# A change to a kernel

A Trainium2 kernel in raw Bass. Each change is traced through the code before it is run; then its result is given, and at the end why.

## The inputs

From the reference program:

~~~python
D_MODEL = 1024
BATCH = 1
SEQ = 512
DEPTH = 2
CHUNK = 64
Q_BLOCK = 128
EPS = 1e-6
ROPE_THETA = 10000.0
CONV_DIM = D_MODEL
CONV_W = 3
SSD_HEADS = 16
SSD_HEAD_DIM = 64
SSD_DIM = SSD_HEADS * SSD_HEAD_DIM
SSD_GROUPS = 2
SSD_STATE = 64
SSD_CONV_W = 4
SSD_CONV_DIM = SSD_DIM + 2 * SSD_GROUPS * SSD_STATE
IN_EVEN = 3 * CONV_DIM + SSD_DIM + SSD_CONV_DIM + SSD_HEADS
MIX_EVEN = CONV_DIM + SSD_DIM
DIFF_HEADS = 8
DIFF_HEAD_DIM = 64
D_FF = 2816
N_EXPERTS = 8
TOP_K = 2
MOE_BLOCK = 128
N_EVEN = (DEPTH + 1) // 2
N_ODD = DEPTH // 2
kernel_name = "hybrid_conv_ssd_diffattn_moe_trunk"
~~~

The reference program's inputs, by name, type and shape:

~~~text
x: float32 [1, 512, 1024]
even_norm_mix: float32 [1, 1024]
even_w_in: float32 [1, 1024, 5392]
even_conv_w: float32 [1, 3, 1024]
ssd_conv_w: float32 [1, 4, 1280]
ssd_conv_b: float32 [1, 1280]
ssd_dt_bias: float32 [1, 16]
ssd_a_log: float32 [1, 16]
ssd_d: float32 [1, 16]
ssd_norm_g: float32 [1, 1024]
even_w_out: float32 [1, 2048, 1024]
even_norm_ffn: float32 [1, 1024]
ffn_w_gate: float32 [1, 1024, 2816]
ffn_w_up: float32 [1, 1024, 2816]
ffn_w_down: float32 [1, 2816, 1024]
odd_norm_mix: float32 [1, 1024]
attn_w_qkv: float32 [1, 1024, 3072]
attn_q_norm: float32 [1, 64]
attn_k_norm: float32 [1, 64]
attn_lambda_q1: float32 [1, 64]
attn_lambda_k1: float32 [1, 64]
attn_lambda_q2: float32 [1, 64]
attn_lambda_k2: float32 [1, 64]
attn_sub_norm: float32 [1, 128]
attn_w_o: float32 [1, 1024, 1024]
odd_norm_ffn: float32 [1, 1024]
moe_w_router: float32 [1, 1024, 8]
moe_w_gate: float32 [1, 8, 1024, 2816]
moe_w_up: float32 [1, 8, 1024, 2816]
moe_w_down: float32 [1, 8, 2816, 1024]
~~~

## The kernel

This version passes the check below. Parts that the changes do not touch are left out, as marked.

~~~python
import math
import numpy as np
import concourse.bass as bass
from concourse import mybir
F32 = mybir.dt.float32
F32R = mybir.dt.float32r
I32 = mybir.dt.int32
U32 = mybir.dt.uint32
ALU = mybir.AluOpType
ACT = mybir.ActivationFunctionType
AX = mybir.AxisListType
P = 128
D = 1024
SEQ = 512
NT = SEQ // P
KD = D // P
EPS = 1e-6
SSD_HEADS, SSD_HD, SSD_N = 16, 64, 64
GROUP_HEADS = SSD_HEADS // 2
XBC_TILES = (D + 4 * SSD_N) // P
COL_CG, COL_HV, COL_Z, COL_XBC = D, 2 * D, 3 * D, 4 * D
COL_END = 4 * D + XBC_TILES * P + SSD_HEADS
# ... lines 23 to 28 left out
FT = FF // P
HALF_FT = FT // 2
HALF_UNITS = (HALF_FT + 1) // 2
E = 8
CAP = 160
MAXPASS = (2 * SEQ + E * (CAP - 1)) // CAP
# ... lines 35 to 39 left out
HL_SLOTS = 4
AHEAD = 3
UNIT = KD * P
U_XBC = 0
U_DT = U_XBC + XBC_TILES
U_Z = U_DT + 1
U_A = U_Z + 8
U_OUT = U_A + 3 * KD
U_FF = U_OUT + 16
FF_HALF = 2 * HALF_FT + 2 * HALF_UNITS
U_QKV = U_FF + 2 * FF_HALF
U_WO = U_QKV + 24
N_UNITS = U_WO + 8
G_Z, G_OUT, G_DOWN, G_QKV, G_WO = 0, 2, 4, 8, 14
R_CONV, R_SCONV, R_SBIAS = 0, 3 * KD, 3 * KD + 4 * XBC_TILES
N_ROWS = R_SBIAS + XBC_TILES
def build_trunk(nc, t, y_dram, h_slots):
    base = (nc.sbuf_base + 63) // 64 * 64
    top = nc.sbuf_usable_end
    def place(name, shape, dtype, offset):
        n = int(np.prod(shape[1:])) * 4
        assert base + offset + n <= top, (name, base + offset + n - top)
        return nc.alloc_sbuf_tensor_at(name, shape, dtype, offset=base + offset), offset + n
    K4 = 4096
    x_sb, o = place("x_sb", [P, NT, D], F32, 0)
    act_a_hi, o = place("act_a_hi", [P, KD, SEQ], F32R, o)
    act_a_lo, o_b = place("act_a_lo", [P, KD, SEQ], F32R, o)
    act_b_hi, o = place("act_b_hi", [P, KD, SEQ], F32R, o_b)
    act_b_lo, o = place("act_b_lo", [P, KD, SEQ], F32R, o)
    raw, o = place("raw", [P, RAW_SLOTS, UNIT], F32, o)
    w_hi, o = place("w_hi", [P, HL_SLOTS, UNIT], F32R, o)
    w_lo, o = place("w_lo", [P, HL_SLOTS, UNIT], F32R, o)
    gain, o = place("gain", [P, D], F32, o)
    htmp, o = place("htmp", [P, D], F32, o)
    ident, o = place("ident", [P, P], F32, o)
# ... lines 75 to 78 left out
    small, o = place("small", [P, 64], F32, o)
    stat, o = place("stat", [P, 64], F32, o)
    scratch = o
    xbcT, o = place("xbcT", [P, XBC_TILES, SEQ], F32, scratch)
    zs, o = place("zs", [P, NT, D], F32, o)
    xs, o = place("xs", [P, D], F32, o)
    b_tok, o = place("b_tok", [P, P], F32, o)
    xdt, o = place("xdt", [P, D], F32, o)
    xw, o = place("xw", [P, D], F32, o)
# ... lines 88 to 90 left out
    state, o = place("state", [P, 512], F32, o)
    es, o = place("es", [P, 48], F32, o)
    dts, o = place("dts", [P, 8, NT * SSD_HEADS], F32, o)
    o_conv = o
    conv_in, o = place("conv_in", [P, 520], F32, o_conv)
    conv_acc, cg_sb = htmp[:, 0:SEQ], htmp[:, SEQ:2 * SEQ]
    o_xs = scratch + XBC_TILES * SEQ * 4 + NT * D * 4
    xbc_in, o2 = place("xbc_in", [P, 2, 516], F32, o_xs)
# ... lines 99 to 104 stand in the diff
    ff_val, o = place("ff_val", [P, 2, SEQ], F32, o)
    q_tok, o = place("q_tok", [P, NT, D], F32, scratch)
    k_tok, o = place("k_tok", [P, NT, D], F32, o)
    v_tok, o = place("v_tok", [P, NT, D], F32, o)
    trig, o = place("trig", [P, NT, 2, 32], F32, o)
    rot_c, o = place("rot_c", [P, 2, NT, HD], F32, o)
    rot_s, o = place("rot_s", [P, 2, NT, HD], F32, o)
    att_small, o = place("att_small", [P, 8 * HD], F32, o)
    head_ss, o = place("head_ss", [P, 64], F32, o)
    rot_tmp, o = place("rot_tmp", [P, SEQ], F32, o_b)
    rot_sum, o = place("rot_sum", [P, SEQ], F32, o)
    sq_tmp, o = place("sq_tmp", [P, SEQ], F32, o)
    qT, o = place("qT", [P, KD, SEQ], F32, SEQ * NT * 4 * 2)
    kT, o = place("kT", [P, KD, SEQ], F32, o)
    probs, o = place("probs", [P, 2, 2, SEQ], F32, scratch)
    diff, o = place("diff", [P, 2, SEQ], F32, o)
    diffT, o = place("diffT", [P, 2, SEQ], F32, o)
    soft, o3 = place("soft", [P, 2, 8], F32, scratch + 64 * 1024 // 1)
    o_tok, o = place("o_tok", [P, NT, D], F32, scratch + NT * D * 4)
    ps = nc.alloc_psum_tensor("ps", [P, 8, 512], F32)
    def flat(ap):
        return ap.bitcast(F32)
    sems = {}
    def sem(name):
        sems[name] = nc.alloc_semaphore(name)
# ... lines 130 to 136 stand in the diff
    rows_turned, cols_ready = sem("rows_turned"), sem("cols_ready")
    sq_done, rms_done, h_ready = sem("sq_done"), sem("rms_done"), sem("h_ready")
    turned, hi_ev, lo_ev = sem("turned"), sem("hi_ev"), sem("lo_ev")
    xbc_evac, xbc_conv, xbc_silu = sem("xbc_evac"), sem("xbc_conv"), sem("xbc_silu")
    dt_evac, dt_turned, dt_abs, dt_exp, dt_ready = (sem("dt_evac"), sem("dt_turned"), sem("dt_abs"),
                                                    sem("dt_exp"), sem("dt_ready"))
    z_evac = sem("z_evac")
    cg_evac, cghv_ready, bg_used, ya_hi, ya_lo = (sem("cg_evac"), sem("cghv_ready"), sem("bg_used"),
# ... lines 145 to 149 left out
    dx_ready, y_evac, y_sq, y_rms = sem("dx_ready"), sem("y_evac"), sem("y_sq"), sem("y_rms")
    acc_evac, v_evac = sem("acc_evac"), sem("v_evac")
    ff_silu, ff_mul, ff_hi_done, ff_lo_done = sem("ff_silu"), sem("ff_mul"), sem("ff_hi_done"), sem("ff_lo_done")
# ... lines 153 to 168 left out
    units = [feature_unit(w_in, COL_XBC + P * f) for f in range(XBC_TILES)]
# ... lines 170 to 173 left out
    for half in range(2):
        units += [feature_unit(w, P * f) for f in range(half * HALF_FT, (half + 1) * HALF_FT)
                  for w in (w_gate, w_up)]
        units += [token_unit(w_down, half * HALF_FT + 2 * k, 512 * g, min(2, HALF_FT - 2 * k))
# ... lines 178 to 185 left out
    for s, at in enumerate((scratch, scratch + 24576, NT * D * 4, NT * D * 4 + 24576)):
        wg, o = place(f"w_gate{s}", [P, KD, 2 * P], F32, at)
        wu, o = place(f"w_up{s}", [P, KD, 2 * P], F32, o)
        wd, o = place(f"w_down{s}", [P, 2, D], F32, o)
        w_slots.append((wg, wu, wd))
    assert o <= NT * D * 4 * 4
    w_in = [sem(f"w_in{s}") for s in range(WSLOTS)]
    moe_in, set_up = sem("moe_in"), sem("set_up")
    w_router, o = place("w_router", [P, KD, E], F32, scratch + 57344)
# ... lines 195 to 198 left out
    assert o <= scratch + 65536
    iota_e, iota_w = rt[:, 272:280], rt[:, 280:296]
    def load_expert_round(sp, e, r):
        wg, wu, wd = w_slots[r % WSLOTS]
        c = slice(2 * P * r, 2 * P * (r + 1))
        for dst, src in ((wg, t["moe_w_gate"][0][e, :, c]), (wu, t["moe_w_up"][0][e, :, c]),
                         (wd, t["moe_w_down"][0][e, c, :])):
            sp.dma_start(dst[:], src.rearrange("(k p) n -> p k n", p=P)).then_inc(w_in[r % WSLOTS], 16)
    block = nc.Block()
    block.__enter__()
    @block.sync
    def _(sp):
# ... lines 211 to 217 stand in the diff
        for i, name in enumerate(("ssd_dt_bias", "ssd_a_log", "ssd_d")):
            sp.dma_start(small[:, 16 * i:16 * i + 16], t[name][0].partition_broadcast(P)).then_inc(small_in, 16)
        def load(u):
            src, (k, n) = units[u]
            if u >= RAW_SLOTS:
                sp.wait_ge(lo_done, u - RAW_SLOTS + 1)
            sp.dma_start(raw[:, u % RAW_SLOTS, 0:k * n].rearrange("p (k n) -> p k n", k=k),
                         src).then_inc(unit_in[u % RAW_SLOTS], 16)
        def load_gain(k):
            sp.wait_ge(h_ready, NT * k)
            sp.dma_start(gain[:], gains[k][0].partition_broadcast(P)).then_inc(gain_in, 16)
        zero_blocks = [(rows, r) for r in range(0, y_dram.shape[0], P) for rows in (y_dram, h_slots)]
        for u in range(N_UNITS):
            load(u)
            if U_XBC + 5 <= u:
                if u == U_XBC + 5:
                    sp.wait_ge(zero_ready, 1)
                for rows, r in zero_blocks[2 * (u - U_XBC - 5):2 * (u - U_XBC - 4)]:
                    m = min(P, rows.shape[0] - r)
                    sp.dma_start(rows[r:r + m, :], mix[0:m, 0:D // P, :].rearrange("p a b -> p (a b)")
# ... lines 238 to 240 left out
            if u == U_OUT + 8:
                load_gain(2)
            if u == U_FF + 8:
                load_gain(3)
            if u == U_FF + 2 * FF_HALF - 6:
# ... lines 246 to 251 left out
                sp.dma_start(small[:, 63:64], t["attn_sub_norm"].rearrange("o d -> d o")).then_inc(att_in, 16)
                sp.dma_start(w_router[:], t["moe_w_router"][0].rearrange("(k p) e -> p k e", p=P)).then_inc(moe_in, 16)
        load_gain(4)
        sp.wait_ge(turned, 40)
# ... lines 256 to 258 left out
    def _(pe):
        def begin_unit(u):
            pe.wait_ge(lo_done, u + 1)
        def feature_out(u, bank, xh, xl):
            begin_unit(u)
            s = u % HL_SLOTS
            for k in range(KD):
                wh, wl = w_hi[:, s, k * P:(k + 1) * P], w_lo[:, s, k * P:(k + 1) * P]
                pe.matmul(ps[:, bank, :], wh, xh[:, k, :], start=(k == 0), stop=False)
# ... lines 268 to 276 stand in the diff
                    for k in range(2 * i, min(2 * i + 2, depth)):
                        xh, xl = source(k, tt)
                        c = (k - 2 * i) * 512
                        wh, wl = w_hi[:, s, c:c + 512], w_lo[:, s, c:c + 512]
                        pe.matmul(ps[:, b0 + tt, :], xh, wh, start=(k == 0), stop=False)
                        pe.matmul(ps[:, b0 + tt, :], xh, wl, start=False, stop=False)
                        last = pe.matmul(ps[:, b0 + tt, :], xl, wh, start=False, stop=(k == depth - 1))
# ... lines 284 to 309 stand in the diff
        for tt in range(NT):
            mm = pe.transpose(ps[:, 5, tt * P:(tt + 1) * P], dt_rows[:, tt * P:(tt + 1) * P], ident[:])
        mm.then_inc(dt_turned, 1)
        pe.wait_ge(xbc_evac, XBC_TILES)
        token_out(G_Z, U_Z, KD, of(act_a_hi, act_a_lo))
        pe.wait_ge(dt_abs, 1)
        token_out(G_Z + 1, U_Z + 4, KD, of(act_a_hi, act_a_lo))
        def ssd_first(c):
            ts = slice(c * P, (c + 1) * P)
            if c >= 1:
                pe.wait_ge(y_evac, c)
                pe.wait_ge(state_ready, c)
            else:
                pe.wait_ge(xbc_silu, XBC_TILES)
                pe.wait_ge(z_evac, 2 * NT)
                pe.wait_ge(dt_ready, 1)
            for f in range(KD):
                pe.transpose(ps[:, 3 + f // 4, (f % 4) * P:(f % 4 + 1) * P], xbcT[:, f, ts], ident[:])
            pe.transpose(ps[:, 5, 0:P], xbcT[:, KD, ts], ident[:]).then_inc(xs_turned, 1)
# ... lines 329 to 332 left out
            for g in range(2):
                r = slice(64 * g, 64 * g + 64)
                pe.drain()
                mm = pe.matmul(ps[:, 5, 192 + P * g:192 + P * g + P], xbcT[r, KD, ts], xbcT[r, KD + 1, ts],
                               start=True, stop=True)
            mm.then_inc(ssd_small, 1)
# ... lines 339 to 346 left out
        def ssd_second(c):
            ts = slice(c * P, (c + 1) * P)
# ... lines 349 to 356 left out
            if c >= 1:
                for g in range(2):
                    r = slice(64 * g, 64 * g + 64)
                    mm = pe.matmul(ps[:, 6 + g, :], xbcT[r, KD + 1, ts], state[r, :], start=True, stop=True)
            if c < NT - 1:
                pe.wait_ge(es_ready, c + 1)
                for g in range(2):
                    r = slice(64 * g, 64 * g + 64)
                    mm = pe.matmul(ps[r, 5, :], b_tok[:, r], xw[:, 512 * g:512 * g + 512], start=True, stop=True)
            mm.then_inc(ssd_out, 1)
        for a in range(KD):
# ... lines 368 to 371 left out
            feature_out(U_A + 3 * a, 0, act_a_hi, act_a_lo)
            if a % 2:
                decay_sums(a // 2, 2)
            if a >= 1:
                pe.wait_ge(cghv_ready, a)
            feature_out(U_A + 3 * a + 1, 1, act_a_hi, act_a_lo)
            if a % 2:
                decay_sums(a // 2, 3)
            if a >= 1:
# ... lines 381 to 406 stand in the diff
            token_out(G_DOWN + 2 * half, u0 + 2 * HALF_FT, HALF_FT, of(ff_hi, ff_lo))
            if half:
# ... lines 409 to 417 stand in the diff
        pe.wait_ge(qk_ready, 16)
        pe.wait_ge(acc_evac, 40)
        pe.wait_ge(v_evac, 8)
        for i, source in enumerate((q_tok, k_tok)):
            for pair in range(PAIRS):
                n = 8 * i + pair
                if n >= 4:
                    pe.wait_ge(qk_evac, n - 3)
                for tt in range(NT):
                    mm = pe.transpose(ps[:, n % 4, tt * P:(tt + 1) * P],
                                      source[:, tt, pair * P:(pair + 1) * P], ident[:])
                mm.then_inc(qk_turned, 1)
# ... lines 430 to 432 left out
        for n in range(N + 3):
            if n < N:
# ... lines 435 to 438 left out
                for m in range(2):
                    r = slice(64 * m, 64 * m + 64)
                    b = 2 * (n % 2) + m
                    pe.matmul(ps[:, b, 0:w], qT[r, pair, i * P:(i + 1) * P], kT[r, pair, 0:w],
                              start=True, stop=False, skip_group_check=True)
                    mm = pe.matmul(ps[:, b, w - 64:w], att_small[r, 0:P], att_small[r, P:P + 64],
                                   start=False, stop=True, skip_group_check=True)
                mm.then_inc(scores_done, 1)
            if 2 <= n < N + 2:
# ... lines 448 to 451 left out
                for b in range(i + 1):
                    mm = pe.transpose(ps[:, 4 + n % 2, b * P:(b + 1) * P],
                                      diff[:, n % 2, b * P:(b + 1) * P], ident[:])
                mm.then_inc(diff_turned, 1)
            if n >= 3:
                pair, i = items[n - 3]
                pe.wait_ge(diffT_ready, n - 2)
                if n >= 5:
                    pe.wait_ge(heads_evac, n - 4)
                for b in range(i + 1):
# ... lines 462 to 470 stand in the diff
    def _(act):
        made = [0]
        def high_parts(upto):
            while made[0] <= min(upto, N_UNITS - 1):
                u = made[0]
                act.wait_ge(unit_in[u % RAW_SLOTS], 16 * (u // RAW_SLOTS + 1))
                if u >= HL_SLOTS:
                    act.wait_ge(unit_used, u - HL_SLOTS + 1)
                act.activation(w_hi[:, u % HL_SLOTS, 0:size(u)], raw[:, u % RAW_SLOTS, 0:size(u)],
                               ACT.Copy).then_inc(hi_done, 1)
                made[0] += 1
# ... lines 482 to 509 stand in the diff
                if f >= 2:
                    act.wait_ge(xbc_conv, f - 1)
                act.activation(xbc_in[:, f % 2, 3:515], ps[:, f % 4, :], ACT.Copy).then_inc(xbc_evac, 1)
            if f >= 1:
                act.wait_ge(xbc_conv, f)
                act.activation(xbcT[:, f - 1, :], xbc_acc[:, (f - 1) % 2, :], ACT.Silu).then_inc(xbc_silu, 1)
        after(U_DT)
        act.activation(dt_rows[:], ps[:, 4, :], ACT.Copy).then_inc(dt_evac, 1)
        for g in range(2):
            high_parts(U_Z + 4 * g + AHEAD)
            if g == 0:
                high_parts(U_Z + 4)
            after(U_Z + 4 * g + 3)
            for tt in range(NT):
                act.activation(zs[:, tt, 512 * g:512 * g + 512], ps[:, 4 * g + tt, :], ACT.Silu).then_inc(z_evac, 1)
        act.wait_ge(dt_abs, 1)
        act.activation(dts[:, 3, :], dts[:, 2, :], ACT.Exp, scale=-1.0)
        act.activation(small[:, 48:64], small[:, 16:32], ACT.Exp).then_inc(dt_exp, 1)
        def ssd_first(c):
# ... lines 529 to 536 left out
            if c >= 1:
                act.wait_ge(y_evac, c)
# ... lines 539 to 548 left out
        def ssd_second(c):
            act.wait_ge(y_evac, c + 1)
            for g in range(2):
                act.activation(xw[:, 512 * g:512 * g + 512], zs[:, c, 512 * g:512 * g + 512], ACT.Square,
                               accum_out=stat[:, 40 + 2 * c + g:41 + 2 * c + g])
            act.drain().then_inc(y_sq, 1)
        for a in range(KD):
            after(U_A + 3 * a)
            if a >= 1:
                act.wait_ge(cghv_ready, a)
            act.activation(cg_sb, ps[:, 0, :], ACT.Copy).then_inc(cg_evac, 1)
            if a % 2:
                decays(a // 2, 2)
            high_parts(U_A + 3 * a + 2 + AHEAD)
            if a % 2:
                decays(a // 2, 3)
            act.wait_ge(unit_used, U_A + 3 * a + 3)
# ... lines 566 to 582 stand in the diff
                n = half * HALF_FT + f
                after(u0 + 2 * f)
                if n >= 2:
                    act.wait_ge(ff_mul, n - 1)
                act.activation(ff_gate[:, n % 2, :], ps[:, 2 * (n % 2), :], ACT.Silu).then_inc(ff_silu, 1)
                high_parts(u0 + 2 * f + 1 + AHEAD)
                act.wait_ge(ff_mul, n + 1)
                if half and f == 0:
                    act.wait_ge(unit_used, u0)
# ... lines 592 to 600 stand in the diff
            for i in range(4):
                high_parts(U_QKV + 4 * g + i + AHEAD)
            act.wait_ge(unit_used, U_QKV + 4 * g + 4)
            if g < 4:
                for tt in range(NT):
                    n = 4 * g + tt
                    if n >= 1:
                        act.wait_ge(qk_rms, n)
                    act.activation(sq_tmp[:], ps[:, 4 * (g % 2) + tt, :], ACT.Square).then_inc(qk_sq, 1)
                    act.wait_ge(qk_rms, n + 1)
                    act.activation(head_ss[:, 8:16], head_ss[:, 0:8], ACT.Sqrt, scale=1.0 / HD,
                                   bias=stat[:, 60:61]).then_inc(qk_root, 1)
# ... lines 613 to 621 left out
        for n in range(N + 3):
            if n < N:
# ... lines 624 to 628 left out
                for m in range(2):
                    act.activation(probs[:, n % 2, m, 0:w], ps[:, 2 * (n % 2) + m, 0:w], ACT.Exp, scale=SCALE,
                                   bias=soft[:, n % 2, m:m + 1], accum_out=soft[:, n % 2, 2 + m:3 + m])
# ... lines 632 to 637 left out
                    act.wait_ge(heads_out, n - 3)
                act.activation(diffT[:, n % 2, 0:w], ps[:, 4 + n % 2, 0:w], ACT.Copy).then_inc(diffT_ready, 1)
            if n >= 3:
                pair, i = items[n - 3]
                act.wait_ge(heads_evac, n - 2)
                act.drain()
                act.activation(sq_tmp[:, 0:P], o_tok[:, i, pair * P:(pair + 1) * P], ACT.Square,
                               accum_out=head_ss[:, 8 * i + pair:8 * i + pair + 1])
# ... lines 646 to 652 stand in the diff
    def _(pool):
        made = [0]
        def low_parts(upto):
            while made[0] <= min(upto, N_UNITS - 1):
                u = made[0]
                pool.wait_ge(hi_done, u + 1)
                pool.tensor_tensor(w_lo[:, u % HL_SLOTS, 0:size(u)], raw[:, u % RAW_SLOTS, 0:size(u)],
                                   flat(w_hi[:, u % HL_SLOTS, 0:size(u)]), ALU.subtract).then_inc(lo_done, 1)
                made[0] += 1
        pool.memset(ones[:], 1.0)
        pool.memset(ident[:], 0.0)
        pool.drain()
        pool.affine_select(ident[:], ident[:], [[-1, P]], ALU.not_equal, 1.0, base=0, channel_multiplier=1)
# ... lines 666 to 668 left out
        pool.memset(mix[:, 0:D // P, :], 0.0)
        pool.drain().then_inc(zero_ready, 1)
        low_parts(U_A + AHEAD - 1)
        def heads(ap, lo, n):
            return ap[:, lo:lo + n].unsqueeze(2).to_broadcast([P, n, SSD_HD])
        def ssd_first(c):
            pool.wait_ge(xs_evac, c + 1)
            if c >= 1:
                pool.wait_ge(y_evac, c)
# ... lines 678 to 694 left out
        def ssd_second(c):
            pool.wait_ge(ssd_out, c + 1)
            pool.tensor_tensor(xw[:].rearrange("p (h d) -> p h d", h=SSD_HEADS),
                               xs[:].rearrange("p (h d) -> p h d", h=SSD_HEADS),
                               heads(small, 32, 16), ALU.mult).then_inc(dx_ready, 1)
        pool.wait_ge(small_in, 48)
        pool.wait_ge(dt_ready, 1)
        for a in range(KD):
# ... lines 703 to 705 left out
            low_parts(U_A + 3 * a + 2 + AHEAD)
            pool.wait_ge(ya_hi, a + 1)
            pool.tensor_tensor(act_b_lo[:, a, :], conv_acc, flat(act_b_hi[:, a, :]),
# ... lines 709 to 713 left out
        low_parts(U_FF + AHEAD - 1)
        for half in range(2):
            u0 = U_FF + half * FF_HALF
            for f in range(HALF_FT):
                n = half * HALF_FT + f
                low_parts(u0 + 2 * f + 1 + AHEAD)
                pool.wait_ge(ff_hi_done, n + 1)
                pool.tensor_tensor(ff_lo[:, f, :], ff_val[:, n % 2, :], flat(ff_hi[:, f, :]),
                                   ALU.subtract).then_inc(ff_lo_done, 1)
            low_parts(u0 + FF_HALF - 1 + AHEAD)
        low_parts(N_UNITS - 1)
# ... lines 725 to 740 stand in the diff
        def turned_low(n, tt, hi, lo, scale=1.0):
# ... lines 742 to 748 stand in the diff
            return cols[:, r:r + 1]
        def add_to_x(g, last_unit, c0):
            dve.wait_ge(unit_used, last_unit + 1)
            for tt in range(NT):
                xx = x_sb[:, tt, c0:c0 + 512]
                dve.tensor_tensor(xx, ps[:, 4 * (g % 2) + tt, :], xx, ALU.add).then_inc(acc_evac, 1)
        dve.memset(stat[:, 60:61], EPS)
# ... lines 756 to 761 left out
        for f in range(XBC_TILES):
            w = [col(R_SCONV + XBC_TILES * j + f) for j in range(4)]
            src, acc = xbc_in[:, f % 2, :], xbc_acc[:, f % 2, :]
            dve.wait_ge(xbc_evac, f + 1)
# ... lines 766 to 774 left out
        dve.wait_ge(small_in, 48)
        v3 = dts[:, 0, :].rearrange("p (t h) -> p t h", t=NT)
        dve.tensor_tensor(v3, ps[:, 5, :].rearrange("p (t c) -> p t c", t=NT)[:, :, P - 16:P],
                          small[:, 0:16].unsqueeze(1).to_broadcast([P, NT, 16]), ALU.add)
# ... lines 779 to 785 left out
        dve.reciprocal(r, r)
# ... lines 787 to 802 left out
        dve.scalar_tensor_tensor(dts[:, 1, :].rearrange("p (t h) -> p t h", t=NT), v3, -1.0,
                                 small[:, 48:64].unsqueeze(1).to_broadcast([P, NT, 16]), ALU.mult,
# ... lines 805 to 817 left out
        def ssd_second(c):
            def grouped(ap):
                return ap.rearrange("p (h d) -> p h d", h=GROUP_HEADS)
            def spread(rows, lo):
                return es[rows, lo:lo + 8].unsqueeze(2).to_broadcast([rows.stop - rows.start, 8, SSD_HD])
            every = slice(0, P)
# ... lines 824 to 828 left out
            if c < NT - 1:
                if c == 0:
                    dve.tensor_copy(state[:], ps[:, 5, :]).then_inc(state_ready, 1)
                else:
                    for g in range(2):
                        r = slice(64 * g, 64 * g + 64)
# ... lines 835 to 844 left out
            dve.tensor_tensor(zs[:, c, :], zs[:, c, :], xw[:], ALU.mult).then_inc(y_evac, 1)
        for a in range(KD):
# ... lines 847 to 849 left out
            dve.wait_ge(unit_used, U_A + 3 * a + 2)
# ... lines 851 to 861 left out
            dve.wait_ge(unit_used, U_A + 3 * a + 3)
# ... lines 863 to 866 left out
        dve.wait_ge(gain_in, 32)
        dve.reciprocal(stat[:, 48:56], stat[:, 48:56])
        dve.drain()
        for c in range(NT):
            for g in range(2):
                z = zs[:, c, 512 * g:512 * g + 512]
                ins = dve.scalar_tensor_tensor(z, z, stat[:, 48 + 2 * c + g:49 + 2 * c + g],
                                               gain[:, 512 * g:512 * g + 512], ALU.mult, ALU.mult)
            ins.then_inc(h_ready, 1)
            if c >= 1:
                turned_low(1, c - 1, act_a_hi, act_a_lo)
        turned_low(1, NT - 1, act_a_hi, act_a_lo)
        add_to_x(G_OUT, U_OUT + 7, 0)
        add_to_x(G_OUT + 1, U_OUT + 15, 512)
        norm(1)
        for half in range(2):
            u0 = U_FF + half * FF_HALF
            for f in range(HALF_FT):
                n = half * HALF_FT + f
                dve.wait_ge(unit_used, u0 + 2 * f + 2)
# ... lines 887 to 889 left out
                dve.tensor_tensor(ff_val[:, n % 2, :], ps[:, 2 * (n % 2) + 1, :], ff_gate[:, n % 2, :],
                                  ALU.mult).then_inc(ff_mul, 1)
            for g in range(2):
                add_to_x(G_DOWN + 2 * half + g, u0 + 2 * HALF_FT + (g + 1) * HALF_UNITS - 1, 512 * g)
# ... lines 894 to 912 left out
        dve.tensor_scalar(stat[:, 61:62], head_ss[:, 36:37], -LAMBDA_INIT, None, ALU.add)
# ... lines 914 to 918 left out
        for g in range(4):
            dst, i = (q_tok, k_tok)[g // 2], g // 2
            for tt in range(NT):
                n = 4 * g + tt
                bank = ps[:, 4 * (g % 2) + tt, :].rearrange("p (h d) -> p h d", h=8)
# ... lines 924 to 929 left out
                dve.tensor_tensor(tot, bank, c3, ALU.mult)
                dve.tensor_tensor(tmp[:, :, 0:32], bank[:, :, 32:64],
                                  s3[:, 0:32].unsqueeze(1).to_broadcast([P, 8, 32]), ALU.mult)
                dve.tensor_tensor(tmp[:, :, 32:64], bank[:, :, 0:32],
                                  s3[:, 32:64].unsqueeze(1).to_broadcast([P, 8, 32]), ALU.mult).then_inc(acc_evac, 1)
# ... lines 935 to 937 left out
                dve.reciprocal(head_ss[:, 16:24], head_ss[:, 8:16])
# ... lines 939 to 946 left out
        for n in range(N + 3):
# ... lines 948 to 956 left out
            if n >= 3:
                pair, i = items[n - 3]
                dve.wait_ge(heads_out, n - 2)
                dve.tensor_copy(o_tok[:, i, pair * P:(pair + 1) * P],
                                ps[:, 6 + (n - 3) % 2, 0:P]).then_inc(heads_evac, 1)
            if 1 <= n <= N:
# ... lines 963 to 967 left out
                dve.reciprocal(s2[:, 4:6], s2[:, 2:4])
                dve.drain()
                dve.tensor_scalar(s2[:, 5:6], s2[:, 5:6], stat[:, 61:62], None, ALU.mult)
# ... lines 971 to 976 left out
        dve.tensor_scalar(small[:, 63:64], small[:, 63:64], 1.0 - LAMBDA_INIT, None, ALU.mult)
        dve.wait_ge(o_rms, 1)
        dve.reciprocal(head_ss[:, 32:64], head_ss[:, 32:64])
        dve.drain()
        for tt in range(NT):
            v = o_tok[:, tt, :].rearrange("p (h d) -> p h d", h=8)
            dve.tensor_tensor(v, v, head_ss[:, 32 + 8 * tt:40 + 8 * tt].unsqueeze(2).to_broadcast([P, 8, P]),
                              ALU.mult).then_inc(h_ready, 1)
            if tt >= 1:
                turned_low(4, tt - 1, act_b_hi, act_b_lo, small[:, 63:64])
        turned_low(4, NT - 1, act_b_hi, act_b_lo, small[:, 63:64])
        for g in range(2):
            add_to_x(G_WO + g, U_WO + 4 * g + 3, 512 * g)
    block.__exit__(None, None, None)
    return dict(x_sb=x_sb, sem=sem, place=place, ps=ps, gain=gain, gain_in=gain_in, ident=ident, ones=ones,
                t_incl=t_incl, stat=stat, w_slots=w_slots, w_in=w_in, moe_in=moe_in, w_router=w_router,
                rt=rt, idx=idx, top_i=top_i, pass_t=pass_t, load_expert_round=load_expert_round)
def build_experts(nc, out, y_dram, h_slots, x_sb, sem, place, ps, gain, gain_in, ident, ones, t_incl, stat,
                  w_slots, w_in, moe_in, w_router, rt, idx, top_i, pass_t, load_expert_round):
    CAP2 = CAP - P
    o = 4 * NT * D * 4
    hT, _ = place("hT", [P, KD, SEQ], F32, o)
# ... lines 999 to 1003 left out
    x_rows, o = place("x_rows", [P, D], F32, o)
    x_rows2, o = place("x_rows2", [P, D], F32, o)
    y_rows, o = place("y_rows_sb", [P, D], F32, o)
    y_rows2, o = place("y_rows2_sb", [P, D], F32, o)
    h_tok, o = place("h_tok", [P, NT, D], F32, o)
    assert o <= 8 * NT * D * 4
    y_got, _ = place("y_got", [P, 2 * NT, D], F32, NT * D * 4)
    def cut(lo, n):
        return rt[:, lo:lo + n]
    ss, logits, tops = cut(0, 16), cut(16, 32), cut(48, 32)
    chosen, onehot = cut(80, 8), cut(96, 64)
    sel, rank, cnt = cut(160, 32), cut(192, 32), cut(224, 8)
    nb, end, first = cut(232, 8), cut(240, 8), cut(248, 8)
    slot_f, gate, iota_e, iota_w, ones8 = cut(256, 8), cut(264, 8), cut(272, 8), cut(280, 16), cut(296, 8)
    held, step_held = cut(304, 8), cut(312, 8)
    work, gdiff = cut(320, 64), cut(384, 12)
    pass_e, pass_n, pass_k = cut(400, 16), cut(416, 16), cut(432, 16)
    steps = cut(448, 128)
    slot_i, slot_y, npass_i = idx[:, 0:8], idx[:, 8:16], idx[:, 16:17]
    eps = stat[:, 60:61]
# ... lines 1024 to 1043 left out
    def _(sp):
# ... lines 1045 to 1077 left out
        for tt in range(NT):
            sp.wait_ge(out_made, tt + 1)
            sp.dma_start(out[0, tt * P:(tt + 1) * P, :], x_sb[:, tt, :]).then_inc(out_stored, 16)
        sp.wait_ge(out_stored, 16 * NT)
    @block.tensor
    def _(pe):
        pe.sem_inc(down_done, ROUNDS)
        pe.sem_inc(y_free, 1)
        for tt in range(NT):
            pe.wait_ge(h_made, tt + 1)
            for half in range(2):
# ... lines 1089 to 1091 left out
                for j in range(4):
                    c = (4 * half + j) * P
                    mm = pe.transpose(ps[:, b, j * P:(j + 1) * P], h_tok[:, tt, c:c + P], ident[:])
                mm.then_inc(h_turned, 1)
        pe.wait_ge(moe_in, 16)
        for tt in range(NT):
            pe.wait_ge(hT_made, 2 * tt + 2)
            for k in range(KD):
                mm = pe.matmul(ps[:, 4, 8 * tt:8 * tt + 8], hT[:, k, tt * P:(tt + 1) * P], w_router[:, k, :],
                               start=(k == 0), stop=(k == KD - 1))
        mm.then_inc(routed, 1)
        pe.wait_ge(sel_made, 1)
        for tt in range(NT):
# ... lines 1105 to 1107 left out
        for u in range(NT):
            mm = pe.matmul(ps[:, 5, 32:40], ones[:], sel[:, 8 * u:8 * u + 8], start=(u == 0), stop=(u == NT - 1))
        mm.then_inc(ranked, 1)
        def turn_x_main():
            for k in range(KD):
                mm = pe.transpose(ps[:, 6 + k // 4, (k % 4) * P:(k % 4 + 1) * P], x_rows[:, k * P:(k + 1) * P], ident[:])
            mm.then_inc(x_turned, 1)
        def turn_x_rest():
            for k in range(KD):
                mm = pe.transpose(ps[:, 6, k * CAP2:(k + 1) * CAP2], x_rows2[0:CAP2, k * P:(k + 1) * P],
                                  ident[0:CAP2, 0:CAP2])
            mm.then_inc(x_turned, 1)
        def turn_y(lo, n):
            for k in range(KD):
                mm = pe.transpose(ps[0:n, 6 + k // 4, (k % 4) * P:(k % 4 + 1) * P], yT[:, k, lo:lo + n], ident[:])
            mm.then_inc(y_turned, 1)
# ... lines 1124 to 1129 left out
        def one_pass(w, width):
            def hidden(f):
# ... lines 1132 to 1137 left out
                for i in range(2):
                    for k in range(KD):
                        mm = pe.matmul(ps[:, b, i * CAP:i * CAP + width], w_slots[s][i][:, k, c:c + P],
                                       xT[:, k, 0:width], start=(k == 0), stop=(k == KD - 1))
                mm.then_inc(tile_done, 1)
            def down(r):
                pe.wait_ge(hid_made, w * FT + (FT + 2 * r + 2))
                for f in (2 * r, 2 * r + 1):
                    for d in range(KD):
                        mm = pe.matmul(ps[:, d // 3, (d % 3) * CAP:(d % 3) * CAP + width],
                                       w_slots[r % WSLOTS][2][:, f % 2, d * P:(d + 1) * P], hid[:, f, 0:width],
                                       start=(f == 0 and d % 3 == 0), stop=(f == FT - 1), skip_group_check=True)
                mm.then_inc(down_done, 1)
            pe.wait_ge(xT_made, w + 1)
            for r in range(ROUNDS):
# ... lines 1153 to 1156 left out
                if r == 1:
                    pe.wait_ge(acc_read, w + 1)
                    pe.wait_ge(x_copied, w * 2 + 2)
                    turn_y(0, P)
                if r == 2:
                    pe.wait_ge(y_copied, w * 2 + 1)
                    turn_y(P, CAP2)
# ... lines 1164 to 1179 left out
        turn_y(0, P)
        pe.wait_ge(y_copied, 2 * n + 1)
        turn_y(P, CAP2)
    @block.scalar
    def _(act):
        squares = ps[:, 6:8, :].rearrange("p a b -> p (a b)")
        for tt in range(NT):
            act.drain()
            act.activation(squares, x_sb[:, tt, :], ACT.Square, accum_out=ss[:, tt:tt + 1])
        act.drain()
        act.activation(ss[:, 4:8], ss[:, 0:4], ACT.Sqrt, scale=1.0 / D, bias=eps).then_inc(rms, 1)
# ... lines 1191 to 1234 left out
    def _(dve):
# ... lines 1236 to 1238 left out
        dve.reciprocal(ss[:, 4:8], ss[:, 4:8])
        dve.drain()
        dve.wait_ge(gain_in, 80)
        for tt in range(NT):
            dve.scalar_tensor_tensor(h_tok[:, tt, :], x_sb[:, tt, :], ss[:, 4 + tt:5 + tt], gain[:],
# ... lines 1244 to 1247 left out
        for tt in range(NT):
# ... lines 1249 to 1251 left out
        for tt in range(NT):
# ... lines 1253 to 1267 left out
        dve.reciprocal(gate[:, 0:4], gdiff[:, 8:12])
# ... lines 1269 to 1274 left out
        for k in range(1, (SEQ + CAP - 1) // CAP):
# ... lines 1276 to 1352 left out
        for tt in range(NT):
            for k in range(2):
# ... lines 1355 to 1357 left out
                ins = dve.scalar_tensor_tensor(x_sb[:, tt, :], y_got[:, j, :], gate[:, j:j + 1], x_sb[:, tt, :],
# ... lines 1359 to 1366 left out
def build(nc, t, out):
    y_dram = nc.dram_tensor("y_rows", ((MAXPASS + 1) * CAP, D), F32, kind="Internal").ap()
    h_slots = nc.dram_tensor("h_slots", ((MAXPASS + 1) * CAP, D), F32, kind="Internal").ap()
    build_experts(nc, out, y_dram, h_slots, **build_trunk(nc, t, y_dram, h_slots))
def rope_table():
    inv = (1.0 / (10000.0 ** (np.arange(0, HD, 2, dtype=np.float32) / HD))).astype(np.float32)
    ang = np.arange(SEQ, dtype=np.float32)[:, None] * inv[None, :]
    return np.stack([np.cos(ang), np.sin(ang)], axis=1).astype(np.float32)
def kernel(**inputs):
# ... lines 1376 to 1384 left out
    t["rope"] = nc.dram_tensor("in_rope", (SEQ, 2, HD // 2), F32, kind="ExternalInput").ap()
    out = nc.dram_tensor("out_x", (1, SEQ, D), F32, kind="ExternalOutput").ap()
    build(nc, t, out)
    return run_bass_kernel_spmd(nc, [arrays], core_ids=[0]).results[0]["out_x"]
~~~

## The check

Each version is built for the chip and then run in the instruction-level simulator with its race detector on. The run must end, and the outputs must be finite and agree with the reference within bounds. A version can fail by a data race, a semaphore race, a deadlock, NaN or inf, wrong values, a read of memory that it has not written, or a refusal by the build. The simulator fills memory that was never written with NaN and refuses most reads of bytes that still belong to an earlier tile.

## Change 1, to the kernel above

~~~diff
--- before.py
+++ after.py
@@ -99,6 +99,8 @@
     xbc_acc, o2 = place("xbc_acc", [P, 2, SEQ], F32, o2)
     dt_rows, o2 = place("dt_rows", [P, SEQ], F32, o2)
     rows_sb, o2 = place("rows_sb", [P, P], F32, o2)
+    htmp2, o2 = place("htmp2", [P, D], F32, scratch + XBC_TILES * SEQ * 4)
+    normed = (htmp, htmp2)
     ff_hi, o = place("ff_hi", [P, HALF_FT, SEQ], F32R, scratch)
     ff_lo, o = place("ff_lo", [P, HALF_FT, SEQ], F32R, o)
     ff_gate, o = place("ff_gate", [P, 2, SEQ], F32, o)
@@ -130,7 +132,8 @@
         return sems[name]
     unit_in = [sem(f"unit_in{i}") for i in range(RAW_SLOTS)]
     hi_done, lo_done, unit_used = sem("hi_done"), sem("lo_done"), sem("unit_used")
-    x_in, rows_in, small_in, gain_in = sem("x_in"), sem("rows_in"), sem("small_in"), sem("gain_in")
+    x_in = [sem(f"x_in{i}") for i in range(NT)]
+    rows_in, small_in, gain_in = sem("rows_in"), sem("small_in"), sem("gain_in")
     att_in = sem("att_in")
     masks_ready, pads_ready = sem("masks_ready"), sem("pads_ready")
     zero_ready, y_zeroed = sem("zero_ready"), sem("y_zeroed")
@@ -211,7 +214,8 @@
         rows = [(t["even_conv_w"][0].rearrange("j (f p) -> (j f) p", p=P), R_CONV, 3 * KD),
                 (t["ssd_conv_w"][0].rearrange("j (f p) -> (j f) p", p=P), R_SCONV, 4 * XBC_TILES),
                 (t["ssd_conv_b"].rearrange("o (f p) -> (o f) p", p=P), R_SBIAS, XBC_TILES)]
-        sp.dma_start(x_sb[:], t["x"][0].rearrange("(t p) d -> p t d", p=P)).then_inc(x_in, 16)
+        for tt in range(NT):
+            sp.dma_start(x_sb[:, tt, :], t["x"][0, tt * P:(tt + 1) * P, :]).then_inc(x_in[tt], 16)
         sp.dma_start(gain[:], gains[0][0].partition_broadcast(P)).then_inc(gain_in, 16)
         for src, r, n in rows:
             sp.dma_start(rows_sb[r:r + n, :], src).then_inc(rows_in, 16)
@@ -268,9 +272,11 @@
                 pe.matmul(ps[:, bank, :], wh, xl[:, k, :], start=False, stop=False)
                 last = pe.matmul(ps[:, bank, :], wl, xh[:, k, :], start=False, stop=(k == KD - 1))
             last.then_inc(unit_used, 1)
-        def token_out(g, u0, depth, source):
+        def token_out(g, u0, depth, source, between=None):
             b0 = 4 * (g % 2)
             for i in range((depth + 1) // 2):
+                if between:
+                    between(i)
                 begin_unit(u0 + i)
                 s = (u0 + i) % HL_SLOTS
                 for tt in range(NT):
@@ -284,26 +290,67 @@
                 last.then_inc(unit_used, 1)
         def of(hi, lo, k0=0):
             return lambda k, tt: (hi[:, k - k0, tt * P:(tt + 1) * P], lo[:, k - k0, tt * P:(tt + 1) * P])
-        def turn(n, source, first_bank):
+        def turn(n, tt, source):
+            pe.wait_ge(h_ready, NT * n + tt + 1)
+            for half in range(2):
+                i = 8 * n + 2 * tt + half
+                bank = 4 + (2 * tt + half) % 4
+                if 2 * tt + half >= 4:
+                    pe.wait_ge(lo_ev, i - 3)
+                for j in range(4):
+                    c = (4 * half + j) * P
+                    mm = pe.transpose(ps[:, bank, j * P:(j + 1) * P], source(tt)[:, c:c + P], ident[:])
+                mm.then_inc(turned, 1)
+        def normed_tile(tt):
+            return normed[tt % 2]
+        def turned_parts(n, tt):
+            pe.wait_ge(lo_ev, 8 * n + 2 * tt + 2)
+        def first_features(n, u0):
+            turn(n, 0, normed_tile)
+            turn(n, 1, normed_tile)
+            for half in range(2):
+                turned_parts(n, 2 * half + 1)
+                cut = slice(256 * half, 256 * half + 256)
+                for i in range(4):
+                    if half == 0:
+                        begin_unit(u0 + i)
+                    s = (u0 + i) % HL_SLOTS
+                    for k in range(KD):
+                        wh, wl = w_hi[:, s, k * P:(k + 1) * P], w_lo[:, s, k * P:(k + 1) * P]
+                        out, xh, xl = ps[:, i, cut], act_a_hi[:, k, cut], act_a_lo[:, k, cut]
+                        pe.matmul(out, wh, xh, start=(half == 0 and k == 0), stop=False, skip_group_check=True)
+                        pe.matmul(out, wh, xl, start=False, stop=False, skip_group_check=True)
+                        last = pe.matmul(out, wl, xh, start=False, stop=(k == KD - 1), skip_group_check=True)
+                    if half:
+                        last.then_inc(unit_used, 1)
+                    elif i < 2:
+                        turn(n, 2 + i, normed_tile)
+        def first_tokens(n, u0, source, hi, lo):
+            turn(n, 0, source)
+            turn(n, 1, source)
             for tt in range(NT):
-                pe.wait_ge(h_ready, NT * n + tt + 1)
-                for half in range(2):
-                    i = 8 * n + 2 * tt + half
-                    bank = first_bank + (2 * tt + half) % 4
-                    if 2 * tt + half >= 4:
-                        pe.wait_ge(lo_ev, i - 3)
-                    for j in range(4):
-                        c = (4 * half + j) * P
-                        mm = pe.transpose(ps[:, bank, j * P:(j + 1) * P], source(tt)[:, c:c + P], ident[:])
-                    mm.then_inc(turned, 1)
+                turned_parts(n, tt)
+                for i in range(4):
+                    if tt == 0:
+                        begin_unit(u0 + i)
+                    s = (u0 + i) % HL_SLOTS
+                    for k in (2 * i, 2 * i + 1):
+                        xh, xl = of(hi, lo)(k, tt)
+                        c = (k - 2 * i) * 512
+                        wh, wl = w_hi[:, s, c:c + 512], w_lo[:, s, c:c + 512]
+                        pe.matmul(ps[:, tt, :], xh, wh, start=(k == 0), stop=False)
+                        pe.matmul(ps[:, tt, :], xh, wl, start=False, stop=False)
+                        last = pe.matmul(ps[:, tt, :], xl, wh, start=False, stop=(k == KD - 1))
+                    if tt == NT - 1:
+                        last.then_inc(unit_used, 1)
+                if tt + 2 < NT:
+                    turn(n, tt + 2, source)
         pe.wait_ge(masks_ready, 1)
         pe.wait_ge(rows_in, 48)
         pe.transpose(ps[:, 5, 0:N_ROWS], rows_sb[0:N_ROWS, :], ident[0:N_ROWS, 0:N_ROWS]).then_inc(rows_turned, 1)
-        turn(0, lambda tt: htmp, 0)
-        pe.wait_ge(lo_ev, 8)
-        for f in range(XBC_TILES):
-            if f >= 4:
-                pe.wait_ge(xbc_evac, f - 3)
+        first_features(0, U_XBC)
+        for f in range(4, XBC_TILES):
+            pe.wait_ge(xbc_evac, f - 3)
             feature_out(U_XBC + f, f % 4, act_a_hi, act_a_lo)
         feature_out(U_DT, 4, act_a_hi, act_a_lo)
         pe.wait_ge(dt_evac, 1)
@@ -381,26 +428,28 @@
                 pe.wait_ge(bg_used, a)
             feature_out(U_A + 3 * a + 2, 2, act_a_hi, act_a_lo)
             (ssd_second if a % 2 else ssd_first)(a // 2)
+        def turn_y(i):
+            if i in (2, 3):
+                for tt in (2 * i - 4, 2 * i - 3):
+                    turn(1, tt, lambda tt: zs[:, tt, :])
+            if i == 4:
+                turned_parts(1, NT - 1)
         pe.wait_ge(bg_used, KD)
-        pe.wait_ge(y_evac, NT)
-        turn(1, lambda tt: zs[:, tt, :], 0)
         pe.wait_ge(ya_lo, KD)
-        pe.wait_ge(lo_ev, 16)
         def mixed(k, tt):
             return of(act_b_hi, act_b_lo)(k, tt) if k < KD else of(act_a_hi, act_a_lo, KD)(k, tt)
-        token_out(G_OUT, U_OUT, 2 * KD, mixed)
+        token_out(G_OUT, U_OUT, 2 * KD, mixed, turn_y)
         token_out(G_OUT + 1, U_OUT + 8, 2 * KD, mixed)
         pe.wait_ge(acc_evac, 8)
-        turn(2, lambda tt: htmp, 0)
-        pe.wait_ge(lo_ev, 24)
         for half in range(2):
             u0 = U_FF + half * FF_HALF
             if half:
                 pe.wait_ge(acc_evac, 12)
-            for f in range(HALF_FT):
+            else:
+                first_features(2, u0)
+            for f in range(0 if half else 2, HALF_FT):
                 n = half * HALF_FT + f
-                if n >= 2:
-                    pe.wait_ge(ff_mul, n - 1)
+                pe.wait_ge(ff_mul, n - 1)
                 feature_out(u0 + 2 * f, 2 * (n % 2), act_a_hi, act_a_lo)
                 feature_out(u0 + 2 * f + 1, 2 * (n % 2) + 1, act_a_hi, act_a_lo)
             pe.wait_ge(ff_lo_done, HALF_FT * (half + 1))
@@ -409,9 +458,8 @@
                 pe.wait_ge(acc_evac, 16)
             token_out(G_DOWN + 2 * half + 1, u0 + 2 * HALF_FT + HALF_UNITS, HALF_FT, of(ff_hi, ff_lo))
         pe.wait_ge(acc_evac, 24)
-        turn(3, lambda tt: htmp, 0)
-        pe.wait_ge(lo_ev, 32)
-        for g in range(6):
+        first_tokens(3, U_QKV, normed_tile, act_a_hi, act_a_lo)
+        for g in range(1, 6):
             if g >= 2:
                 pe.wait_ge(acc_evac, 24 + 4 * (g - 1))
             token_out(G_QKV + g, U_QKV + 4 * g, KD, of(act_a_hi, act_a_lo))
@@ -462,9 +510,7 @@
                     mm = pe.matmul(ps[:, 6 + (n - 3) % 2, 0:P], diffT[:, (n - 3) % 2, b * P:(b + 1) * P],
                                    v_tok[:, b, pair * P:(pair + 1) * P], start=(b == 0), stop=(b == i))
                 mm.then_inc(heads_out, 1)
-        turn(4, lambda tt: o_tok[:, tt, :], 0)
-        pe.wait_ge(lo_ev, 40)
-        token_out(G_WO, U_WO, KD, of(act_b_hi, act_b_lo))
+        first_tokens(4, U_WO, lambda tt: o_tok[:, tt, :], act_b_hi, act_b_lo)
         pe.wait_ge(heads_evac, N)
         token_out(G_WO + 1, U_WO + 4, KD, of(act_b_hi, act_b_lo))
     @block.scalar
@@ -482,28 +528,32 @@
         def after(u):
             high_parts(u + AHEAD)
             act.wait_ge(unit_used, u + 1)
-        def sums_of_squares(k):
+        def root_mean_squares(k, tile_ready):
             for tt in range(NT):
+                tile_ready(tt)
                 act.drain()
                 act.activation(squares, x_sb[:, tt, :], ACT.Square,
                                accum_out=stat[:, 8 * k + tt:8 * k + tt + 1])
-            act.drain()
-            act.activation(stat[:, 8 * k + 4:8 * k + 8], stat[:, 8 * k:8 * k + 4], ACT.Sqrt,
-                           scale=1.0 / D, bias=stat[:, 60:61]).then_inc(rms_done, 1)
-        def turned_high(n, hi, first_bank, scale=1.0):
+                act.drain()
+                act.activation(stat[:, 8 * k + 4 + tt:8 * k + 5 + tt], stat[:, 8 * k + tt:8 * k + tt + 1], ACT.Sqrt,
+                               scale=1.0 / D, bias=stat[:, 60:61]).then_inc(rms_done, 1)
+        def turned_high(n, hi, scale=1.0):
             for tt in range(NT):
                 for half in range(2):
                     i = 8 * n + 2 * tt + half
                     act.wait_ge(turned, i + 1)
                     act.activation(hi[:, 4 * half:4 * half + 4, tt * P:(tt + 1) * P],
-                                   ps[:, first_bank + (2 * tt + half) % 4, :].rearrange("p (a b) -> p a b", a=4),
+                                   ps[:, 4 + (2 * tt + half) % 4, :].rearrange("p (a b) -> p a b", a=4),
                                    ACT.Copy, scale=scale).then_inc(hi_ev, 1)
-        squares = ps[:, 6:8, :].rearrange("p a b -> p (a b)")
-        act.wait_ge(x_in, 16)
+        def load_root_table():
+            act.activation(stat[:, 62:63], stat[:, 60:61], ACT.Sqrt)
+        squares = ps[:, 0:2, :].rearrange("p a b -> p (a b)")
         act.wait_ge(pads_ready, 1)
-        sums_of_squares(0)
+        load_root_table()
+        root_mean_squares(0, lambda tt: act.wait_ge(x_in[tt], 16))
+        high_parts(AHEAD - 1)
+        turned_high(0, act_a_hi)
         high_parts(AHEAD)
-        turned_high(0, act_a_hi, 0)
         for f in range(XBC_TILES + 1):
             if f < XBC_TILES:
                 after(U_XBC + f)
@@ -566,17 +616,19 @@
             act.wait_ge(bg_used, a + 1)
             act.activation(act_b_hi[:, a, :], conv_acc, ACT.Copy).then_inc(ya_hi, 1)
             (ssd_second if a % 2 else ssd_first)(a // 2)
+        high_parts(U_OUT + AHEAD)
         act.drain()
         act.activation(stat[:, 48:56], stat[:, 40:48], ACT.Sqrt, scale=2.0 / D,
                        bias=stat[:, 60:61]).then_inc(y_rms, 1)
-        turned_high(1, act_a_hi, 0)
+        high_parts(U_OUT + 1 + AHEAD)
+        turned_high(1, act_a_hi)
         for g in range(2):
             for i in range(8):
                 high_parts(U_OUT + 8 * g + i + AHEAD)
-        act.wait_ge(acc_evac, 8)
+        load_root_table()
         act.wait_ge(unit_used, U_FF)
-        sums_of_squares(1)
-        turned_high(2, act_a_hi, 0)
+        root_mean_squares(1, lambda tt: act.wait_ge(acc_evac, 5 + tt))
+        turned_high(2, act_a_hi)
         for half in range(2):
             u0 = U_FF + half * FF_HALF
             for f in range(HALF_FT):
@@ -592,9 +644,9 @@
                 act.activation(ff_hi[:, f, :], ff_val[:, n % 2, :], ACT.Copy).then_inc(ff_hi_done, 1)
             for i in range(2 * HALF_UNITS):
                 high_parts(u0 + 2 * HALF_FT + i + AHEAD)
-        act.wait_ge(acc_evac, 24)
-        sums_of_squares(2)
-        turned_high(3, act_a_hi, 0)
+        load_root_table()
+        root_mean_squares(2, lambda tt: act.wait_ge(acc_evac, 21 + tt))
+        turned_high(3, act_a_hi)
         act.wait_ge(lam_exp, 1)
         act.activation(head_ss[:, 34:36], head_ss[:, 32:34], ACT.Exp).then_inc(lam_exp, 1)
         for g in range(6):
@@ -646,7 +698,7 @@
         act.drain()
         act.activation(head_ss[:, 32:64], head_ss[:, 0:32], ACT.Sqrt, scale=1.0 / P,
                        bias=stat[:, 60:61]).then_inc(o_rms, 1)
-        turned_high(4, act_b_hi, 0, small[:, 63:64])
+        turned_high(4, act_b_hi, small[:, 63:64])
         for i in range(8):
             high_parts(U_WO + i + AHEAD)
     @block.gpsimd
@@ -725,16 +777,17 @@
     @block.vector
     def _(dve):
         def norm(k):
-            dve.wait_ge(rms_done, (0, 1, 2)[k] + 1)
             n = (0, 2, 3)[k]
-            dve.reciprocal(stat[:, 8 * k + 4:8 * k + 8], stat[:, 8 * k + 4:8 * k + 8])
-            dve.drain()
             dve.wait_ge(gain_in, 16 * (n + 1))
             for tt in range(NT):
-                if tt >= 1:
-                    dve.wait_ge(turned, 8 * n + 2 * tt)
-                dve.scalar_tensor_tensor(htmp[:], x_sb[:, tt, :], stat[:, 8 * k + 4 + tt:8 * k + 5 + tt],
-                                         gain[:], ALU.mult, ALU.mult).then_inc(h_ready, 1)
+                dve.wait_ge(rms_done, 4 * k + tt + 1)
+                r = stat[:, 8 * k + 4 + tt:8 * k + 5 + tt]
+                dve.reciprocal(r, r)
+                dve.drain()
+                if tt >= 2:
+                    dve.wait_ge(turned, 8 * n + 2 * tt - 2)
+                dve.scalar_tensor_tensor(normed[tt % 2][:], x_sb[:, tt, :], r, gain[:], ALU.mult,
+                                         ALU.mult).then_inc(h_ready, 1)
                 if tt >= 1:
                     turned_low(n, tt - 1, act_a_hi, act_a_lo)
             turned_low(n, NT - 1, act_a_hi, act_a_lo)
@@ -742,7 +795,7 @@
             for half in range(2):
                 dve.wait_ge(hi_ev, 8 * n + 2 * tt + half + 1)
                 dve.scalar_tensor_tensor(lo[:, 4 * half:4 * half + 4, tt * P:(tt + 1) * P],
-                                         ps[:, (2 * tt + half) % 4, :].rearrange("p (a b) -> p a b", a=4), scale,
+                                         ps[:, 4 + (2 * tt + half) % 4, :].rearrange("p (a b) -> p a b", a=4), scale,
                                          flat(hi[:, 4 * half:4 * half + 4, tt * P:(tt + 1) * P]),
                                          ALU.mult, ALU.subtract).then_inc(lo_ev, 1)
         def col(r):
~~~

### Trace

1. Hunks in the diff's order.
- `htmp2` is placed at `scratch + XBC_TILES * SEQ * 4`, and `normed` alternates with `htmp`.
- `x_in` becomes four semaphores with four loads.
- `token_out` gains `between`.
- `turn` handles one tile and uses banks 4..7. `first_features` and `first_tokens` interleave turns with matmuls in banks 0..3.
- In the PE stream, `first_features(0, U_XBC)` is used. `turn_y` replaces the y turn, and the `y_evac` wait goes. `first_features(2, u0)`, `first_tokens(3, U_QKV, ...)` and `first_tokens(4, U_WO, ...)` are used.
- In the ACT stream, the root is taken per tile, `squares` moves to banks 0..1, `load_root_table` writes `stat[:, 62:63]`, and some `high_parts` calls move.
- In the DVE stream, the norm is per tile and the low parts read banks 4..7.

2. Does `htmp2` hit live data? XBC_TILES = 1280/128 = 10, so it starts at scratch + 20480, which is `zs[:, 0, :]`. In norm 0, zs is written only after later units. In norm 1 the bytes lie in `ff_hi` tile 10 and `ff_lo` tiles 0 and 1 (22528 is the boundary). The first `ff_hi` write follows `ff_mul`, which follows `unit_used` from matmuls issued after turn(2, 3). In norm 2 they lie in `k_tok[:, 1, :]`, written from g=2 on, after the turns. DVE writes all D columns before each turn reads them. No overlap in time.

3. Is a normed buffer rewritten too early? For tt=2 DVE waits for `turned` 8n+2, meaning both halves of tile 0 are read. For tt=3 it waits for 8n+4, meaning tile 1 is read. The two buffers are guarded by `dve.wait_ge(turned, 8 * n + 2 * tt - 2)`.

4. Roots: ACT increments `rms_done` once per tile, 12 in all, and DVE waits for 4k+tt+1. A drain separates the accumulator output from the Sqrt that reads it, and `dve.drain()` separates the reciprocal from its use. The counts agree.

5. Squares in banks 0 and 1. For k=1, ACT waits for `acc_evac` 5+tt. The first four increments are the reads of banks 0..3, so DVE is then in banks 4..7, and `act.wait_ge(unit_used, U_FF)` ends the matmuls. For k=2, counts 17..20 are banks 0..3 and 21..24 are banks 4..7, so 21+tt is right. PE writes bank 0 again only after `lo_ev`, hence after `hi_ev`, which ACT raises after all its squares.

6. Bank 5 at the start: PE puts the row transpose there, and turn(0, 0) half 1 now writes bank 5 too after `h_ready` 1. Whether DVE copies the rows out before norm(0) is in left-out lines 756 to 761, so this stays open.

7. `first_features(0, 0)`: can it stall? ACT makes units 0..2 by `high_parts(AHEAD - 1)`, then runs `turned_high(0, ...)` for all eight halves. PE issues turn 0 and turn 1 (`turned` = 4) and waits for `lo_ev` 4. It then runs unit 0, turn 2, unit 1, turn 3 (`turned` = 8), unit 2 and `begin_unit(3)`. All turns precede unit 3, so ACT finishes `turned_high` and makes unit 3. In half 1 the four units are still in their four slots, and `unit_used` rises in order. This one runs through, thanks to `elif i < 2: turn(n, 2 + i, ...)`.

8. The same for n=2: the last call before it reaches U_OUT+15+3 = U_FF+2, so U_FF+3 is missing until ACT leaves `turned_high(2)`. The turns again precede `begin_unit(U_FF + 3)`. No stall.

9. The y turn: ACT makes U_OUT+3, later U_OUT+4 after `unit_used` U_OUT+1, which PE gives at i=0. PE at i=2 turns tiles 0 and 1, at i=3 tiles 2 and 3, and at i=4 waits for `lo_ev` 16. Units up to U_OUT+4 exist, so no stall.

10. The removed `pe.wait_ge(y_evac, NT)`: h_ready still guards the turns, but `token_out(G_OUT, ...)` at i=0 now writes banks 0..3 with only `bg_used`, `ya_lo` and `begin_unit`'s `lo_done` awaited. `ssd_first` uses bank 3 for the transposes. If `ssd_second(3)` leaves a y product in bank 3 for DVE, that read is unordered against the tt=3 matmuls. Lines 349 to 356 and the DVE readers are left out, so a bank race is possible here but not shown.

11. `first_tokens(3, U_QKV, ...)`: does unit U_QKV+3 exist in time? The last ACT call before it is `high_parts(u0 + 2 * HALF_FT + i + AHEAD)` with half=1. HALF_FT = 11, HALF_UNITS = 6, i = 11 and FF_HALF = 34, so the bound is U_QKV-1+3 = U_QKV+2. Then come `load_root_table()`, `root_mean_squares(2, ...)` and `turned_high(3, act_a_hi)`, none of which makes high parts.

12. PE by hand: turn(3, 0) and turn(3, 1) bring `turned` to 28. `turned_parts(3, 0)` waits for `lo_ev` 26, which ACT and DVE supply. At tt=0, units U_QKV, +1 and +2 pass `begin_unit`. At i=3, `begin_unit(U_QKV + 3)` waits for `lo_done` ≥ U_QKV+4. The call `turn(n, tt + 2, source)` stands after this whole i loop.

13. ACT by hand: `turned_high(3)` handles i = 24..27 (`turned` 25..28). At tt=2 it waits for `turned` ≥ 29. Only PE's turn(3, 2) gives that. The next `high_parts(U_QKV + 4 * g + i + AHEAD)` comes after `turned_high` and the lambda Exp.

14. Could another engine free it? `hi_done` comes only from ACT's `high_parts`; Pool's `low_parts` waits for `hi_done` u+1, and `lo_done` comes only from Pool. The slot is not the limit: U_QKV+3 needs `unit_used` ≥ U_QKV, already met. So PE waits for Pool, Pool for ACT, and ACT for PE. The cycle holds for every timing. The old code issued all four turns before its first `begin_unit`, so ACT could leave `turned_high`.

15. `first_tokens(4, U_WO, ...)` has the same shape: high parts reach U_QKV+20+3+3 = U_WO+2 by the printed calls. It lies later and is not reached.

16. Weighing: the cycle at U_QKV+3 rests wholly on printed lines and is certain. The bank 3 race of step 10 would come earlier in the run, and bank 5 of step 6 would give wrong column weights, but both hang on unseen lines. The forecast is a deadlock in the QKV projection, with a bank race as the main rival.

Verdict before the run: it deadlocks (chance of passing: 3 in 100).

### Result

The version failed with a data race.

~~~text
PsumBankConflict: PSUM bank conflict (core 0): DVE READ(ps) and the earlier PE WRITE(ps) both use PSUM bank 3, partitions 0-31, and nothing orders them: the earlier instruction is PE instruction #1337 and engine DVE is only synchronized with PE instructions through #1313.
Prior Instruction I-2005 :  PE Matmult out=[dt.float32@ps_set+1536:[[4096, 128], [1, 512]]] in=[dt.float32r@w_hi_55_set+3584:[[4096, 128], [1, 512]], dt.float32r@act_b_lo_53_set+896:[[4096, 128], [1, 128]]] start_tensor_calc=False stop_tensor_calc=False tile_size=(128, 128) tile_position=(0, 0)  update:S[unit_used]++1
Current Instruction I-7890 : DVE TensorTensor wait:S[dx_ready]>=4 out=[dt.float32@xw_71_set:[[1024, 128], [1, 512]]] in=[dt.float32@ps_set+1536:[[4096, 128], [1, 512]], dt.float32@xw_71_set:[[1024, 128], [1, 512]]] op=AluOpType.add 
~~~

## Trying a fix

Step 10: DVE's `xw` add, waiting for `dx_ready` 4, reads bank 3; PE #1337 (`act_b_lo` offset 896: k=1, tt=3) ends unit `U_OUT` there. Restoring `pe.wait_ge(y_evac, NT)` orders them. The stalls of steps 11–15 need `U_QKV + 3` and `U_WO + 3` made before `turned_high`.

~~~diff
--- before.py
+++ after.py
@@ -436,4 +436,5 @@
                 turned_parts(1, NT - 1)
         pe.wait_ge(bg_used, KD)
+        pe.wait_ge(y_evac, NT)
         pe.wait_ge(ya_lo, KD)
         def mixed(k, tt):
@@ -646,4 +647,5 @@
                 high_parts(u0 + 2 * HALF_FT + i + AHEAD)
         load_root_table()
+        high_parts(U_QKV + AHEAD)
         root_mean_squares(2, lambda tt: act.wait_ge(acc_evac, 21 + tt))
         turned_high(3, act_a_hi)
@@ -699,4 +701,5 @@
         act.activation(head_ss[:, 32:64], head_ss[:, 0:32], ACT.Sqrt, scale=1.0 / P,
                        bias=stat[:, 60:61]).then_inc(o_rms, 1)
+        high_parts(U_WO + AHEAD)
         turned_high(4, act_b_hi, small[:, 63:64])
         for i in range(8):
~~~

`y_evac` 4 follows DVE's last bank 3 read and needs nothing from `U_OUT`, so the wait cannot stall; y's root and turns still overlap the first matmuls. The early high parts need `unit_used` of `U_QKV` and `U_WO`, both reached without the coming turns, so all four units exist before `begin_unit`. Remaining risks are left-out SP waits before those loads and a later bank or buffer race that the first fault hid. Chance of passing: 85 in 100.

The patched version passed the check.

The patched version passed, not run on a chip. The restored wait cures the race and adds more order than needed: it also holds back tiles 0 to 2 of `U_OUT`, which write banks 0 to 2, so their overlap with the last scan reads is given up. The per-tile turns and roots stay. No run shows the stall of steps 11 to 15, so the two `high_parts` hunks are not proven separately.

## Why change 1 failed

A PE write to a PSUM bank must be ordered, by a wait of its own or through other engines, after the last access by another engine to the same quadrants of that bank. Before the change PE waits ahead of `token_out(G_OUT, ...)` gave this: `y_evac`, `h_ready` and `lo_ev` inside the y turn, and `lo_ev` 16. The change deleted the first and moved the others to i=2 through i=4, behind the first writes. DVE's `zs` multiply reads `xw` and raises `y_evac`, so the count follows the bank read.

A chip could be harmed too, if the two accesses overlap in time or the matmul comes first (not run). The Trainium skill's PSUM page makes a TensorE write against a VectorE read of one bank and quadrant a `PSUM_COLLISION` with wrong reads. An early matmul would also overwrite the scan output.

The trace in hindsight. Step 10 found the deleted wait and the right bank, then left it as "possible here but not shown", and step 16 ranked it below the deadlock. The printed code allowed a firmer guess. The A units use banks 0, 1 and 2, and `ssd_second` puts the state product in bank 5 and the carried term in 6 and 7. That likely leaves banks 3 and 4 for a chunk's 1024 output columns. The race comes earlier in the run, as step 16 itself says, so it is met first.

The deadlock of steps 11 to 14 stands on its arithmetic, not run here because the race stopped the version. The patched version makes U_QKV+3 and U_WO+3 before `turned_high`, so that cycle cannot form in it.

Step 6's open point on bank 5 is settled: those lines are the same in the patched version, which passed.

Step 2 has a slip: 20480 to 24576 covers `ff_hi` tile 10 and `ff_lo` tile 0 only. Its conclusion holds.

To carry over. When a change removes or moves a wait that stood before a block of PE matmuls, list every PSUM bank the block writes and name the wait, direct or through another engine, that still follows the last read or write there by another engine. Where such an access is not printed, work out its likely bank by elimination, and rank faults by which one the run meets first.
